# A change to a kernel

A Trainium2 kernel in raw Bass. Each change is traced through the code before it is run; then its result is given, and at the end why.

## The inputs

From the reference program:

~~~python
D_MODEL = 1024
BATCH = 1
SEQ = 512
DEPTH = 2
N_A = DEPTH // 2
N_B = DEPTH - N_A
N_DENSE = (DEPTH + 1) // 2
N_MOE = DEPTH // 2
POOL_WINDOWS = (2, 4, 8, 16)
N_POOL_GROUPS = len(POOL_WINDOWS)
GW = D_MODEL // N_POOL_GROUPS
HEAD_DIM = 64
N_HEADS = D_MODEL // HEAD_DIM
Q_BLOCK = 128
D_FF = 2816
N_EXPERTS = 8
TOP_K = 2
D_FF_EXPERT = 3584
EXPERT_BLOCK = 128
RMS_EPS = 1e-6
kernel_name = "yoco_pool_stickbreak_moe_trunk"
_drawn_inputs = setup_inputs
def setup_inputs(seed: int = 0) -> dict:
    key = jax.random.key(seed)
    ks = jax.random.split(key, 16)
    f32 = jnp.float32
    def nrm(k, shape, fan_in):
        return jax.random.normal(k, shape, f32) * (fan_in ** -0.5)
    def gain(k, shape):
        return 1.0 + 0.02 * jax.random.normal(k, shape, f32)
    return {
        "x": jax.random.normal(ks[0], (BATCH, SEQ, D_MODEL), f32),
        "g_mix": gain(ks[1], (DEPTH, D_MODEL)),
        "g_ffn": gain(ks[2], (DEPTH, D_MODEL)),
        "pool_w": nrm(ks[3], (N_A, N_POOL_GROUPS, GW, GW), GW),
        "pool_scale": gain(ks[4], (N_A, D_MODEL)),
        "g_kv": gain(ks[5], (D_MODEL,)),
        "w_kv": nrm(ks[6], (D_MODEL, 2 * D_MODEL), D_MODEL),
        "w_q": nrm(ks[7], (N_B, D_MODEL, D_MODEL), D_MODEL),
        "w_o": nrm(ks[8], (N_B, D_MODEL, D_MODEL), D_MODEL),
        "ffn_in": nrm(ks[9], (N_DENSE, D_MODEL, 2 * D_FF), D_MODEL),
        "ffn_out": nrm(ks[10], (N_DENSE, D_FF, D_MODEL), D_FF),
        "w_router": nrm(ks[11], (N_MOE, D_MODEL, N_EXPERTS), D_MODEL),
        "moe_in": nrm(ks[12], (N_MOE, N_EXPERTS, D_MODEL, 2 * D_FF_EXPERT), D_MODEL),
        "moe_out": nrm(ks[13], (N_MOE, N_EXPERTS, D_FF_EXPERT, D_MODEL), D_FF_EXPERT),
        "g_final": gain(ks[14], (D_MODEL,)),
    }
def setup_inputs(seed=0):
    import zlib
    import numpy as np
    out = dict(_drawn_inputs(seed))
    spreads = {}
    factors = {'g_kv': 3.289, 'g_final': 2.86}
    for name, (base, spread) in spreads.items():
        noise = np.random.default_rng([zlib.crc32(name.encode()), seed]).standard_normal(out[name].shape)
        drawn = base * np.exp(spread * noise) if base else spread * noise
        out[name] = __import__('jax').numpy.asarray(drawn.astype(out[name].dtype))
    for name, factor in factors.items():
        out[name] = (out[name] * factor).astype(out[name].dtype)
    return out
~~~

## The kernel

This version passes the check below. Parts that the changes do not touch are left out, as marked.

~~~python
from contextlib import ExitStack
import concourse.bass as bass
from concourse import mybir
F32 = mybir.dt.float32
F32R = mybir.dt.float32r
I32 = mybir.dt.int32
U32 = mybir.dt.uint32
ALU = mybir.AluOpType
ACT = mybir.ActivationFunctionType
AX_X = mybir.AxisListType.X
P = 128
def trunk(nc, x, g_mix, g_ffn, pool_w, pool_scale, g_kv, w_kv, w_q, w_o, ffn_in, ffn_out,
          w_router, moe_in, moe_out, g_final, out):
    _, T, D = x.shape
    DT, TT = D // P, T // P
    NG, GW = pool_w.shape[1], pool_w.shape[2]
    WINDOWS = (2, 4, 8, 16)
    FF = ffn_out.shape[1]
    NE, FE = moe_out.shape[1], moe_out.shape[2]
    HD = 64
    NH = D // HD
    EPS = 1e-6
    RING = 4
    SUB = 2048
    CW = SUB // DT
    AHEAD = 3
    F_TILES = FF // P
    F_HALF = (12, F_TILES - 12)
    S_POOL = 0
    S_FFN = 1
    S_IN = (S_FFN, S_FFN + F_HALF[0] + 8)
    S_OUT = (S_FFN + F_HALF[0], S_FFN + F_TILES + 8)
    S_K = S_FFN + F_TILES + 16
    S_V = S_K + 4
    S_Q = S_V + 4
    S_O = S_Q + 4
    S_MOE = S_O + 4
    NT = 144
    MAX_EXTRA = (2 * T - 1) // NT
    MAX_TASKS = NE + MAX_EXTRA
    FE_TILES = FE // P
    SUBS_IN = FE_TILES
    Q_OUT = D // 256
    SUBS_OUT = Q_OUT * 4
    FS = FE_TILES // 4
    SUBS_TASK = SUBS_IN + SUBS_OUT
    assert SUBS_TASK % RING == 0 and SUBS_IN % RING == 0
    with ExitStack() as ctx:
        base = 16512
        place = [base]
        def at(name, shape, dt, offset):
            return nc.alloc_sbuf_tensor_at(name, shape, dt, offset=offset)
        def take(nbytes):
            o = place[0]
            place[0] += nbytes
            return o
# ... lines 57 to 59 left out
        o_big = take(12 * T * 4 * 2)
        o_tmp = take(5 * T * 4)
        o_const = place[0]
# ... lines 63 to 72 left out
        PAD = WINDOWS[-1]
# ... lines 74 to 76 left out
        KT = at("KT", [P, DT, T], F32, o_big)
        QT = at("QT", [P, DT, T], F32, o_big + 16384)
        V = at("V", [P, TT, D], F32, o_big + 32768)
        SEG = {0: 0, 1: 512, 3: 896, 2: 1024}
        HC = 1280
        E = at("E", [P, 2, HC], F32, o_tmp)
# ... lines 83 to 86 left out
        def const(name, shape, dt=F32):
            n = 4
            for s in shape[1:]:
                n *= s
            return at(name, shape, dt, take((n + 31) // 32 * 32))
        NV = 6 * DT
        gains_in = at("gains_in", [NV, P], F32, o_tmp)
        gains = const("gains", [P, NV])
# ... lines 95 to 105 left out
        SLOTS = 2 * P
        o_pick = o_big
        pick = at("pick", [P, TT, SLOTS], F32, o_pick)
# ... lines 109 to 111 left out
        x_sel = at("x_sel", [P, 2, DT, NT], F32R, o_xT)
        hid = at("hid", [P, 2, FE_TILES, NT], F32R, o_xT + 2 * DT * NT * 4)
        o_yT = o_xT + 2 * (DT + FE_TILES) * NT * 4
        yT = at("yT", [P, 2, 2, SLOTS], F32, o_yT)
        assert o_yT + 4 * SLOTS * 4 <= o_big
        gate_s = at("gate_s", [P, 2, 2, NT], F32, o_tmp)
        up_s = at("up_s", [P, 2, 2, NT], F32, o_tmp + 4 * NT * 4)
        y_s = at("y_s", [P, 2, 2, NT], F32, o_tmp + 8 * NT * 4)
        TC = MAX_TASKS + 1
        o_t = [o_tmp]
        def table(name, shape, dt=F32):
            n = 4
            for k in shape[1:]:
                n *= k
            a = at(name, shape, dt, o_t[0])
            o_t[0] += (n + 31) // 32 * 32
            return a
        logits, top_v = table("logits", [P, TT, NE]), table("top_v", [P, TT, NE])
        top_i, top_f = table("top_i", [P, TT, NE], U32), table("top_f", [P, TT, NE])
        first, second = table("first", [P, TT, NE]), table("second", [P, TT, NE])
        chosen, gate_e = table("chosen", [P, TT, NE]), table("gate_e", [P, TT, NE])
        rank, row_e = table("rank", [P, TT, NE]), table("row_e", [P, TT, NE])
        gates = table("gates", [P, 4, TT])
        cnt = table("cnt", [P, NE])
        extra = table("extra", [P, 3, NE])
        cum = table("cum", [P, 4, NE + 4])
        before = table("before", [P, NE])
        n_f = table("n_f", [P, 1])
        is_mine = table("is_mine", [P, TC, NE])
        is_past = table("is_past", [P, 2, TC - NE, NE])
        start = table("start", [P, TC, NE])
        e_f = table("e_f", [P, TC])
        wide = table("wide", [P, TT, TC, NE])
        assert o_t[0] <= o_const
        pos = const("pos", [P, TT, TC])
        row_gate = const("row_gate", [P, TT, TC, 2])
        task_e = const("task_e", [P, TC], I32)
        n_tasks_i = const("n_tasks_i", [P, 1], I32)
        slot_iota = const("slot_iota", [P, NT])
        e_iota = const("e_iota", [P, NE])
        row0 = const("row0", [P, TT])
        spare_row = const("spare_row", [P, 2])
# ... lines 154 to 157 left out
        info = const("info", [P, 2, 2])
        info_t = const("info_t", [P, 2])
        info_row = const("info_row", [P, 2], I32)
        ss = const("ss", [P, TT])
        primed = const("primed", [P, 7])
        wait_holder = const("wait_holder", [P, 1])
        y2_dram = nc.dram_tensor("y2_dram", (2 * T + SLOTS, D), F32, kind="Internal").ap()
        y2_in = at("y2_in", [P, TT, 2, D], F32, o_xT)
        sq_out = at("sq_out", [P, 2, D], F32, o_xT + TT * 2 * D * 4)
        psum = ctx.enter_context(nc.psum_tensor("psum", [P, 8, T], F32))
        assert place[0] <= nc.sbuf_usable_end, place[0]
        def sem(name):
            return ctx.enter_context(nc.semaphore(name))
# ... lines 171 to 184 left out
        hp_step = sem("hp_step")
# ... lines 186 to 197 left out
        gap_ready, gap_exp, chosen_ready, ranks_done, tables_ready = (
            sem("gap_ready"), sem("gap_exp"), sem("chosen_ready"), sem("ranks_done"), sem("tables_ready"))
        cleared = sem("cleared")
        pick_ready, sel_done, sel_hi, sel_lo, info_done, info_ready = (
            sem("pick_ready"), sem("sel_done"), sem("sel_hi"), sem("sel_lo"), sem("info_done"),
            sem("info_ready"))
        g_half, g_summed, g_silu, u_half, u_summed, m_ready, mh_hi, mh_lo = (
            sem("g_half"), sem("g_summed"), sem("g_silu"), sem("u_half"), sem("u_summed"),
            sem("m_ready"), sem("mh_hi"), sem("mh_lo"))
        y_half, yT_ready, y_turned, y_kept, rows_stored = (
            sem("y_half"), sem("yT_ready"), sem("y_turned"), sem("y_kept"), sem("rows_stored"))
        y2_landed, sum_step, ss_ready, root_end, out_ready = (
            [sem(f"y2_landed{k}") for k in range(TT)], sem("sum_step"), sem("ss_ready"), sem("root_end"), sem("out_ready"))
        G_MIX, G_FFN, G_SCALE, G_KV = 0, 16, 32, 40
        def load(sp, c, dst, src, I=0):
            if not (isinstance(I, int) and c + 4 * I < RING):
                sp.wait_ge(lo_ready, c + 4 * I - RING + 1)
            sp.dma_start(dst, src).then_inc(raw_landed[c % RING], 16)
        def split_hi(act, c, I=0):
            act.wait_ge(raw_landed[c % RING], 16 * (c // RING + I + 1))
            if not (isinstance(I, int) and c + 4 * I < RING):
                act.wait_ge(w_used, c + 4 * I - RING + 1)
            act.activation(w_hi[:, c % RING, :], raw[:, c % RING, :], ACT.Copy).then_inc(hi_ready, 1)
        def split_lo(dve, c, I=0):
            dve.wait_ge(hi_ready, c + 4 * I + 1)
            dve.tensor_tensor(w_lo[:, c % RING, :], raw[:, c % RING, :],
                              w_hi[:, c % RING, :].bitcast(F32), ALU.subtract).then_inc(lo_ready, 1)
        def product(pe, o, whi, wlo, hi, lo, start, stop):
            pe.matmul(o, whi, hi, start=start, stop=False)
            pe.matmul(o, whi, lo, start=False, stop=False)
            return pe.matmul(o, wlo, hi, start=False, stop=stop)
        def w_tile(c, k, f, n=CW):
            s = slice(k * n + f * P, k * n + f * P + P)
            return w_hi[:, c % RING, s], w_lo[:, c % RING, s]
        def in_columns(w, c0, n=CW):
            return w.rearrange("(k p) n -> p k n", p=P)[:, :, c0:c0 + n]
        def sub3(c, k, n):
            return raw[:, c % RING, 0:k * n].rearrange("p (k n) -> p k n", k=k)
        def column_done(eng, c, f, I=0):
            eng.wait_ge(w_used if f else half_done, c + 4 * I + 1)
        def column_done_q(eng, m, I):
            eng.wait_ge(w_used if m % 2 else half_done, S_Q + m // 2 + I + 1)
        PAIRS = FE_TILES // 2
        C2 = S_MOE + SUBS_IN
        def task_loop(eng, body):
            eng.wait_ge(tables_ready, 1)
            n_tasks = eng.value_load(n_tasks_i[0:1, 0:1], min_val=NE, max_val=MAX_TASKS)
            with eng.Fori(0, MAX_TASKS) as t:
                with eng.If(t < n_tasks):
                    body(t)
            return n_tasks
        def head_z(h):
            return psum[:, 3 * (h % 2):3 * (h % 2) + 3, :].rearrange("p b t -> p (b t)")[:, 0:HC]
        block = ctx.enter_context(nc.Block())
        @block.sync
        def _(sp):
            for t in range(TT):
                sp.dma_start(x_in[:, t, :], x[0, t * P:(t + 1) * P, :]).then_inc(x_landed[t], 16)
            c = S_POOL
            load(sp, c, sub3(c, DT, GW), in_columns(pool_w[0].rearrange("g c n -> (g c) n"), 0))
# ... lines 258 to 275 left out
            def task_loads(t, e):
                w1 = moe_in[0][bass.ds(e, 1)].rearrange("a (k p) n -> p (a k) n", p=P)
                w2 = moe_out[0][bass.ds(e, 1)].rearrange("a (f p) n -> p (a f) n", p=P)
                T11 = t * (SUBS_TASK // RING)
                with sp.Fori(0, PAIRS // 2) as i:
                    for j in range(4):
                        c = S_MOE + j
                        load(sp, c, sub3(c, DT, CW),
                             w1[:, :, bass.ds(4 * P * i + ((j % 2) * FE + (j // 2) * CW), CW)], T11 + i)
                with sp.Fori(0, Q_OUT) as q:
                    for j in range(4):
                        load(sp, C2 + j, sub3(C2 + j, FS, CW),
                             w2[:, j * FS:(j + 1) * FS, bass.ds(CW * q, CW)], T11 + q)
            with sp.Fori(0, NE) as t:
                task_loads(t, t)
            sp.wait_ge(tables_ready, 1)
            n_tasks = sp.value_load(n_tasks_i[0:1, 0:1], min_val=NE, max_val=MAX_TASKS)
            with sp.Fori(NE, MAX_TASKS) as t:
                with sp.If(t < n_tasks):
                    task_loads(t, sp.value_load(task_e[0:1, bass.ds(t, 1)], min_val=0, max_val=NE - 1))
            for j in range(AHEAD):
                load(sp, S_MOE + j, raw[:, (S_MOE + j) % RING, 0:8], ffn_in[0, 0:P, 0:8], n_tasks * (SUBS_TASK // RING))
            sp.wait_ge(rows_stored, 32 * n_tasks + 32)
            sp.wait_ge(sel_lo, DT * n_tasks + DT)
            for k in range(TT):
                sp.dma_start(y2_in[:, k, :, :], y2_dram[2 * k * P:2 * (k + 1) * P, :]
                             .rearrange("(p two) d -> p two d", two=2)).then_inc(y2_landed[k], 16)
            for k in range(TT):
                sp.wait_ge(out_ready, k + 1)
                sp.dma_start(out[0, k * P:(k + 1) * P, :], x2_rows[:, k, :]).then_inc(stored, 16)
            sp.wait_ge(stored, 16 * TT)
        @block.gpsimd
        def _(pool):
# ... lines 309 to 342 left out
            pool.iota(e_iota[:, :], pattern=[[1, NE]], base=0, channel_multiplier=0, **f).then_inc(cleared, 1)
            pool.iota(row0[:, :], pattern=[[2 * P, TT]], base=1, channel_multiplier=2, **f).then_inc(cleared, 1)
            pool.iota(spare_row[:, :], pattern=[[P, 2]], base=2 * T + 1, channel_multiplier=1,
                      **f).then_inc(cleared, 1)
# ... lines 347 to 349 left out
            pool.wait_ge(o_added, DT)
            pool.memset(pick[:, :, NT:], 0.0).then_inc(cleared, 1)
            pool.memset(yT[:, :, :, NT:], 0.0).then_inc(cleared, 1)
            for h in range(2):
                c = slice(h * (D // 2), (h + 1) * (D // 2))
                pool.dma_start(g_row[:, c], g_final[c].partition_broadcast(P)).then_inc(rows_stored, 16)
            def task(t):
                with pool.Fori(0, PAIRS // 2) as i:
                    for p in range(2):
                        n = PAIRS * t + 2 * i + p
                        place_ = bass.ds(4 * i + 2 * p, 2)
                        pool.wait_ge(m_ready, n + 3)
                        pool.tensor_copy(hid[:, 0, place_, :], up_s[:, p, :, :]).then_inc(mh_hi, 1)
                        pool.wait_ge(mh_hi, n + 1)
                        pool.tensor_tensor(hid[:, 1, place_, :], up_s[:, p, :, :],
                                           hid[:, 0, place_, :].bitcast(F32), ALU.subtract).then_inc(mh_lo, 1)
                pool.wait_ge(y_kept, 4 * t + 6)
                pool.tensor_tensor(wait_holder[:, :], eps[:, :], eps[:, :], ALU.add)
                for b, n in enumerate((P, NT - P)):
                    pool.indirect_dma_start(
                        out=y2_dram[:, :],
                        out_offset=bass.IndirectOffsetOnAxis(ap=info_row[0:n, b:b + 1].bitcast(U32), axis=0),
                        in_=y_rows[0:n, b, :], in_offset=None).then_inc(rows_stored, 16)
            for k in range(2):
                pool.memset(ss[:, k:k + 1], 0.0).then_inc(mh_lo, 1)
# ... lines 375 to 383 left out
            def square(n, d):
                if d >= 2:
                    act.wait_ge(acc_step, 6 * (n - 1) + max(1, d - 2))
                elif n > 1:
                    act.wait_ge(sq_summed, n - 1)
                act.activation(tmp[:, d % 2, :], xT[:, d, :], ACT.Square).then_inc(sq_ready, 1)
            def root(n):
                act.wait_ge(sq_summed, n)
                act.activation(tmp[:, 2, :], psum[:, 0, :], ACT.Sqrt, bias=eps[:, :],
                               scale=1.0 / D).then_inc(root_ready, 1)
            def h_round(n):
                for d in range(DT):
                    act.wait_ge(hf_ready, DT * (n - 1) + d + 1)
                    act.activation(hT_hi[:, d, :], tmp[:, 3 + d % 2, :], ACT.Copy).then_inc(h_hi, 1)
# ... lines 398 to 419 left out
            def hidden(c, F, I):
                column_done(act, c, F % 2, I)
                if F >= 2 or not isinstance(I, int):
                    act.wait_ge(hm_ready, F + 4 * I - 1)
                act.activation(tmp[:, F % 2, :], psum[:, F % 2, :], ACT.Silu).then_inc(sil_ready, 1)
            def hidden_round(F, I, place_):
                act.wait_ge(hm_ready, F + 4 * I + 1)
                act.activation(place_, tmp[:, 3 + F % 2, :], ACT.Copy).then_inc(hid_hi_ready, 1)
# ... lines 428 to 438 left out
                def pair(p, I):
                    c = S_IN[half] + 2 * p + AHEAD
                    split_hi(act, c, I)
                    for f in range(2):
                        hidden(c - AHEAD, f0 + 2 * p + f, I)
                    split_hi(act, c + 1, I)
                    for f in range(2):
                        hidden_round(f0 + 2 * p + f, I, hid_hi[:, bass.ds(2 * p + f + 4 * I, 1), :]
                                     .rearrange("p a t -> p (a t)"))
# ... lines 448 to 480 left out
            def keep_q(m, I=0):
                column_done_q(act, m, I)
                act.activation(QT[:, bass.ds(m + 2 * I, 1), :].rearrange("p a t -> p (a t)"), psum[:, 7 if m else 6, :],
                               ACT.Copy, scale=HD ** -0.5).then_inc(proj_kept, 1)
# ... lines 485 to 487 left out
            def softplus_part(h, I):
                n, first_uses = h + 4 * I, isinstance(I, int) and h < 2
                act.wait_ge(z_done, n + 1)
                if not first_uses:
                    act.wait_ge(av_done, n - 1)
                e = E[:, h % 2, :]
                act.activation(e, head_z(h), ACT.Abs).then_inc(abs_ready, 1)
                act.wait_ge(abs_ready, n + 1)
                act.activation(e, e, ACT.Exp, scale=-1.0).then_inc(exp_ready, 1)
                act.wait_ge(exp_ready, n + 1)
                act.activation(e, e, ACT.Ln, bias=1.0).then_inc(ln_ready, 1)
            def weights(h, I):
                act.wait_ge(c_done, h + 4 * I + 1)
                act.activation(E[:, h % 2, :], head_z(h), ACT.Exp).then_inc(a_ready, 1)
            def o_round(p, I):
                act.wait_ge(av_done, 2 * p + 4 * I + 2)
                act.activation(oT_hi[:, bass.ds(p + 2 * I, 1), :].rearrange("p a t -> p (a t)"), psum[:, 6, :],
                               ACT.Copy).then_inc(o_hi_ready, 1)
# ... lines 506 to 537 left out
            def keep_x2(d):
                act.wait_ge(x2_turned, d + 1)
                act.activation(x2_rows[:, :, d * P:(d + 1) * P], psum[:, 6 + d % 2, :].rearrange("p (t f) -> p t f", t=TT),
                               ACT.Copy).then_inc(x2_kept, 1)
# ... lines 542 to 556 left out
            def select(t):
                for k in range(DT):
                    act.wait_ge(sel_done, DT * t + k + 1)
                    act.activation(x_sel[:, 0, k, :], psum[:, k % 4, 0:NT], ACT.Copy,
                                   scale=gains[:, G_FFN + DT + k:G_FFN + DT + k + 1]).then_inc(sel_hi, 1)
            select(0)
            def task(t):
                T11 = t * (SUBS_TASK // RING)
                with act.Fori(0, PAIRS // 2) as i:
                    for p in range(2):
                        n = PAIRS * t + 2 * i + p
                        c = S_MOE + 2 * p
                        split_hi(act, c + AHEAD, T11 + i)
                        column_done(act, c, 1, T11 + i)
                        act.wait_ge(m_ready, n + 1)
                        act.activation(gate_s[:, p, :, :], psum[:, 0:2, NT:2 * NT], ACT.Copy).then_inc(g_half, 1)
                        split_hi(act, c + 1 + AHEAD, T11 + i)
                        act.wait_ge(g_summed, n + 2)
                        act.activation(gate_s[:, p, :, :], gate_s[:, p, :, :], ACT.Silu).then_inc(g_silu, 1)
                        column_done(act, c + 1, 1, T11 + i)
                        act.wait_ge(mh_lo, n + 1)
                        act.activation(up_s[:, p, :, :], psum[:, 2:4, NT:2 * NT], ACT.Copy).then_inc(u_half, 1)
                for q in range(Q_OUT):
                    for j in range(4):
                        split_hi(act, C2 + 4 * q + j + AHEAD, T11)
                    column_done(act, C2 + 4 * q + 3, 1, T11)
                    b = 4 + 2 * (q % 2)
                    if q >= 2:
                        act.wait_ge(yT_ready, 4 * t + q - 1)
                    act.activation(y_s[:, q % 2, :, :], psum[:, b:b + 2, NT:2 * NT], ACT.Copy).then_inc(y_half, 1)
                select(t + 1)
# ... lines 588 to 598 left out
        def _(dve):
            steps = [0]
            def chained(i):
                steps[0] += 1
                i.then_inc(hp_step, 1)
                dve.wait_ge(hp_step, steps[0])
# ... lines 605 to 634 left out
            def add_squares(n, d):
                dve.wait_ge(sq_ready, DT * (n - 1) + d + 1)
                if d == 1:
                    i = dve.tensor_tensor(tmp[:, 2, :], tmp[:, 0, :], tmp[:, 1, :], ALU.add)
                else:
                    dve.wait_ge(acc_step, 6 * (n - 1) + d - 1)
                    i = dve.tensor_tensor(tmp[:, 2, :], tmp[:, 2, :], tmp[:, d % 2, :], ALU.add)
                i.then_inc(acc_step, 1)
            def rstd(n):
                dve.wait_ge(root_ready, n)
                dve.reciprocal(tmp[:, 2, :], tmp[:, 2, :]).then_inc(rstd_ready, 1)
                dve.wait_ge(rstd_ready, n)
            def normed(o, d, g):
                return dve.scalar_tensor_tensor(o, xT[:, d, :], gains[:, g + d:g + d + 1],
                                                tmp[:, 2, :], ALU.mult, ALU.mult)
            def h_minus(n, d):
                dve.wait_ge(h_hi, DT * n + d + 1)
                dve.tensor_tensor(hT_lo[:, d, :], tmp[:, 3 + d % 2, :], hT_hi[:, d, :].bitcast(F32),
                                  ALU.subtract).then_inc(h_lo, 1)
            def norm_tiles(n, g):
                for d in range(DT):
                    if d >= 2:
                        dve.wait_ge(h_lo, DT * n + d - 1)
                    normed(tmp[:, 3 + d % 2, :], d, g).then_inc(hf_ready, 1)
                    if d:
                        h_minus(n, d - 1)
                h_minus(n, DT - 1)
# ... lines 662 to 673 left out
            for half in range(2):
                nf = F_HALF[half]
                def pair(p, I):
                    c = S_IN[half] + 2 * p + AHEAD
                    split_lo(dve, c, I)
                    F = f0 + 2 * p
# ... lines 680 to 726 left out
            def softplus(h, I):
                n = h + 4 * I
                dve.wait_ge(ln_ready, n + 1)
                e, hi = E[:, h % 2, :], sp_hi[:, :]
                dve.scalar_tensor_tensor(e, head_z(h), 0.0, e, ALU.max, ALU.add).then_inc(sp_ready, 1)
                if h or not isinstance(I, int):
                    dve.wait_ge(c_done, n)
                dve.wait_ge(sp_ready, n + 1)
                dve.tensor_copy(hi, e).then_inc(sph_ready, 1)
                dve.wait_ge(sph_ready, n + 1)
                dve.tensor_tensor(sp_lo[:, :], e, hi.bitcast(F32), ALU.subtract).then_inc(spl_ready, 1)
            def o_minus(p, I):
                dve.wait_ge(o_hi_ready, p + 2 * I + 1)
                q = bass.ds(p + 2 * I, 1)
                flat = lambda a: a.rearrange("p a t -> p (a t)")
                dve.tensor_tensor(flat(oT_lo[:, q, :]), psum[:, 6, :], flat(oT_hi[:, q, :]).bitcast(F32),
                                  ALU.subtract).then_inc(o_lo_ready, 1)
            softplus(0, 0)
            softplus(1, 0)
# ... lines 746 to 759 left out
            for d in range(DT):
                column_done(dve, S_O + d // 2, d % 2)
                dve.tensor_tensor(xT[:, d, :], xT[:, d, :], psum[:, d % 4, :], ALU.add).then_inc(o_added, 1)
                if d % 2 and d >= 3:
                    split_lo(dve, S_MOE + (d - 3) // 2)
# ... lines 765 to 775 left out
            chained(i)
            dve.tensor_tensor(gates[:, 0, :], top_v[:, :, 1], top_v[:, :, 0], ALU.subtract).then_inc(gap_ready, 1)
            chained(dve.tensor_copy(top_f[:, :, :], top_i[:, :, :]))
            for t in range(TT):
                dve.tensor_scalar(first[:, t, :], e_iota[:, :], top_f[:, t, 0:1], None, ALU.is_equal)
                i = dve.tensor_scalar(second[:, t, :], e_iota[:, :], top_f[:, t, 1:2], None, ALU.is_equal)
            chained(i)
            dve.tensor_tensor(chosen[:, :, :], first[:, :, :], second[:, :, :], ALU.add).then_inc(chosen_ready, 1)
            def picks(table_, t):
                for k in range(TT):
                    slot = table_[:, k, bass.ds(t, 1)]
                    dve.tensor_scalar(pick[:, k, 0:NT], slot_iota[:, :], slot, None, ALU.is_equal)
                    i = dve.tensor_scalar(pick_r[:, k, :], slot_iota[:, :], slot, rstd_tok[:, k:k + 1],
                                          ALU.is_equal, ALU.mult)
                i.then_inc(pick_ready, 1)
            FAR = 8192.0
            dve.wait_ge(ranks_done, 1)
            chained(dve.scalar_tensor_tensor(rank[:, :, :], psum[:, 4, 0:TT * NE].rearrange("p (t e) -> p t e", e=NE),
                                             FAR, chosen[:, :, :], ALU.add, ALU.mult))
            chained(dve.tensor_scalar(rank[:, :, :], rank[:, :, :], -FAR, None, ALU.add))
            chained(dve.tensor_copy(cnt[:, :], psum[:, 4, 64:64 + NE]))
            dve.wait_ge(cleared, 7)
            picks(rank, 0)
            dve.wait_ge(gap_exp, 1)
            chained(dve.tensor_scalar(gates[:, 0, :], gates[:, 1, :], 1.0, None, ALU.add))
            chained(dve.reciprocal(gates[:, 2, :], gates[:, 0, :]))
            chained(dve.tensor_tensor(gates[:, 3, :], gates[:, 1, :], gates[:, 2, :], ALU.mult))
            for t in range(TT):
                i = dve.tensor_scalar(gate_e[:, t, :], second[:, t, :], gates[:, 3, t:t + 1], None, ALU.mult)
            chained(i)
            for t in range(TT):
                dve.scalar_tensor_tensor(gate_e[:, t, :], first[:, t, :], gates[:, 2, t:t + 1], gate_e[:, t, :],
                                         ALU.mult, ALU.add)
                i = dve.tensor_scalar(row_e[:, t, :], second[:, t, :], row0[:, t:t + 1], None, ALU.add)
            chained(i)
            ks = range(1, (T - 1) // NT + 1)
            chained(dve.tensor_scalar(extra[:, 0, :], cnt[:, :], float(NT), None, ALU.is_gt))
            for k in ks[1:]:
                chained(dve.scalar_tensor_tensor(extra[:, (k - 1) % 3, :], cnt[:, :], float(k * NT),
                                                 extra[:, (k - 2) % 3, :], ALU.is_gt, ALU.add))
            ex = extra[:, (ks[-1] - 1) % 3, :]
            chained(dve.memset(cum[:, :, :], 0.0))
            chained(dve.tensor_copy(cum[:, 0, 4:], ex))
            for r in range(3):
                chained(dve.tensor_tensor(cum[:, r + 1, 4:], cum[:, r, 4:], cum[:, r, 4 - 2 ** r:4 - 2 ** r + NE],
                                          ALU.add))
            upto = cum[:, 3, 4:]
            chained(dve.tensor_tensor(before[:, :], upto, ex, ALU.subtract))
            dve.tensor_scalar(n_f[:, :], cum[:, 3, 3 + NE:4 + NE], float(NE), None, ALU.add)
            XT = TC - NE
            for j in range(XT):
                dve.tensor_scalar(is_past[:, 0, j, :], upto, float(j), None, ALU.is_le)
                dve.tensor_scalar(is_past[:, 1, j, :], before[:, :], float(j), None, ALU.is_le)
                i = dve.tensor_scalar(start[:, NE + j, :], before[:, :], float(NT), float(1 - (1 + j) * NT),
                                      ALU.mult, ALU.add)
# ... lines 831 to 835 left out
            def over_tasks(a):
                return a[:, :, :].unsqueeze(2).to_broadcast([P, TT, TC, NE])
            def over_tokens(a):
                return a[:, :, :].unsqueeze(1).to_broadcast([P, TT, TC, NE])
            chained(dve.tensor_reduce(e_f[:, NE:], is_past[:, 0, :, :], AX_X, ALU.add))
            chained(dve.tensor_copy(e_f[:, 0:NE], e_iota[:, :]))
            chained(dve.tensor_scalar(e_f[:, :], e_f[:, :], float(NE - 1), None, ALU.min))
            chained(dve.tensor_copy(task_e[:, :], e_f[:, :]))
            chained(dve.tensor_copy(n_tasks_i[:, :], n_f[:, :]))
            chained(dve.tensor_tensor(wide[:, :, :, :], over_tasks(rank), over_tokens(start), ALU.add))
            chained(dve.tensor_tensor(wide[:, :, :, :], wide[:, :, :, :], over_tokens(is_mine), ALU.mult))
            chained(dve.tensor_reduce(pos[:, :, :], wide[:, :, :, :], AX_X, ALU.add))
            chained(dve.tensor_scalar(pos[:, :, :], pos[:, :, :], -1.0, None, ALU.add))
            for n, a in enumerate((row_e, gate_e)):
                chained(dve.tensor_tensor(wide[:, :, :, :], over_tasks(a), over_tokens(is_mine), ALU.mult))
                chained(dve.tensor_reduce(row_gate[:, :, :, n], wide[:, :, :, :], AX_X, ALU.add))
            dve.memset(primed[:, 0:1], 0.0).then_inc(tables_ready, 1)
            for k, first_count in enumerate((m_ready, m_ready, y_kept, y_kept, g_summed, u_summed)):
                dve.memset(primed[:, k + 1:k + 2], 0.0).then_inc(first_count, 1)
            dve.wait_ge(g_summed, 1)
            def select(t):
                for k in range(DT):
                    dve.wait_ge(sel_hi, DT * t + k + 1)
                    dve.scalar_tensor_tensor(x_sel[:, 1, k, :], psum[:, k % 4, 0:NT],
                                             gains[:, G_FFN + DT + k:G_FFN + DT + k + 1],
                                             x_sel[:, 0, k, :].bitcast(F32), ALU.mult, ALU.subtract).then_inc(sel_lo, 1)
            def keep_rows(t, q):
                dve.wait_ge(y_turned, 4 * t + q + 1)
                b = 4 + 2 * (q % 2)
                cols = slice(q * CW, (q + 1) * CW)
                dve.tensor_scalar(y_rows[:, 0, cols], psum[:, b, 0:CW], info[:, 0, 1:2], None, ALU.mult)
                dve.tensor_scalar(y_rows[0:NT - P, 1, cols], psum[0:NT - P, b, CW:2 * CW],
                                  info[0:NT - P, 1, 1:2], None, ALU.mult).then_inc(y_kept, 1)
            select(0)
            def task(t):
                T11 = t * (SUBS_TASK // RING)
                dve.wait_ge(info_done, t + 1)
                dve.wait_ge(y_kept, 4 * t + 2)
                dve.tensor_copy(info[:, :, :], psum[:, 5, 0:4].rearrange("p (a b) -> p a b", a=2)).then_inc(info_ready, 1)
                with dve.Fori(0, PAIRS // 2) as i:
                    for p in range(2):
                        n = PAIRS * t + 2 * i + p
                        c = S_MOE + 2 * p
                        split_lo(dve, c + AHEAD, T11 + i)
                        dve.wait_ge(g_half, n + 1)
                        dve.tensor_tensor(gate_s[:, p, :, :], gate_s[:, p, :, :], psum[:, 0:2, 0:NT],
                                          ALU.add).then_inc(g_summed, 1)
                        split_lo(dve, c + 1 + AHEAD, T11 + i)
                        dve.wait_ge(u_half, n + 1)
                        dve.tensor_tensor(up_s[:, p, :, :], up_s[:, p, :, :], psum[:, 2:4, 0:NT],
                                          ALU.add).then_inc(u_summed, 1)
                        dve.wait_ge(g_silu, n + 1)
                        dve.wait_ge(u_summed, n + 2)
                        dve.tensor_tensor(up_s[:, p, :, :], up_s[:, p, :, :], gate_s[:, p, :, :],
                                          ALU.mult).then_inc(m_ready, 1)
                dve.wait_ge(rows_stored, 32 * t + 32)
                dve.wait_ge(info_ready, 3 * t + 1)
                dve.scalar_tensor_tensor(info_t[:, :], info[:, :, 0], 0.0, spare_row[:, :],
                                         ALU.is_equal, ALU.mult).then_inc(info_ready, 1)
                dve.wait_ge(info_ready, 3 * t + 2)
                dve.scalar_tensor_tensor(info_row[:, :], info[:, :, 0], -1.0, info_t[:, :],
                                         ALU.add, ALU.add).then_inc(info_ready, 1)
                for q in range(Q_OUT):
                    for j in range(4):
                        split_lo(dve, C2 + 4 * q + j + AHEAD, T11)
                        if j == 1 and q:
                            keep_rows(t, q - 1)
                        if j == 1 and q == 0:
                            picks(pos, t + 1)
                    dve.wait_ge(y_half, 4 * t + q + 1)
                    b = 4 + 2 * (q % 2)
                    dve.tensor_tensor(yT[:, q % 2, :, 0:NT], y_s[:, q % 2, :, :], psum[:, b:b + 2, 0:NT],
                                      ALU.add).then_inc(yT_ready, 1)
                select(t + 1)
                keep_rows(t, Q_OUT - 1)
            task_loop(dve, task)
            def finish(k):
                dve.wait_ge(root_end, k + 1)
                chained(dve.reciprocal(ss[:, k:k + 1], ss[:, k:k + 1]))
                dve.scalar_tensor_tensor(x2_rows[:, k, :], x2_rows[:, k, :], ss[:, k:k + 1], g_row[:, :],
                                         ALU.mult, ALU.mult).then_inc(out_ready, 1)
            for k in range(TT):
                dve.wait_ge(y2_landed[k], 16)
                dve.tensor_tensor(y2_in[:, k, 0, :], y2_in[:, k, 0, :], y2_in[:, k, 1, :],
                                  ALU.add).then_inc(sum_step, 1)
                dve.wait_ge(sum_step, 2 * k + 1)
                dve.tensor_tensor(x2_rows[:, k, :], x2_rows[:, k, :], y2_in[:, k, 0, :], ALU.add).then_inc(sum_step, 1)
                if k:
                    finish(k - 1)
            finish(TT - 1)
        @block.tensor
        def _(pe):
# ... lines 928 to 948 left out
            def norm(n):
                pe.wait_ge(acc_step, 6 * n)
                pe.matmul(psum[:, 0, :], ones[:, :], tmp[:, 2, :], start=True, stop=False)
                pe.wait_ge(sq_ready, DT * n)
                pe.matmul(psum[:, 0, :], ones[:, :], tmp[:, 1, :], start=False, stop=True).then_inc(sq_summed, 1)
# ... lines 954 to 965 left out
            for half in range(2):
                nf = F_HALF[half]
                def pair(p, I):
                    for u in range(2):
                        c = S_IN[half] + 2 * p + u
                        pe.wait_ge(lo_ready, c + 4 * I + 1)
                        for f in range(2):
                            F = f0 + 2 * p + f
# ... lines 974 to 988 left out
                for q in range(4):
                    for s in range(2):
# ... lines 991 to 994 left out
                        for dd in range(2):
# ... lines 996 to 998 left out
                            for f in range(nf // 2):
                                F = s * (nf // 2) + f
# ... lines 1001 to 1037 left out
            def q_part(m, half):
                c = S_Q + m // 2
                if half == 0:
                    pe.wait_ge(lo_ready, c + 1)
                    pe.wait_ge(proj_kept, 3 * DT + max(m - 1, 0) + (m > 1))
                for k in range(4 * half, 4 * half + 4):
                    if m == 0:
                        pe.wait_ge(h_lo, 3 * DT + k + 1)
                    i = product(pe, psum[:, 7 if m else 6, :], *w_tile(c, k, m % 2), hT_hi[:, k, :],
                                hT_lo[:, k, :], k == 0, k == DT - 1)
                if half:
                    i.then_inc(w_used if m % 2 else half_done, 1)
# ... lines 1050 to 1123 left out
            i.then_inc(ranks_done, 1)
            def select(t):
                pe.wait_ge(pick_ready, t + 1)
                for k in range(DT):
                    if k >= 4:
                        pe.wait_ge(sel_lo, DT * t + k - 3)
                    for u in range(TT):
                        i = pe.matmul(psum[:, k % 4, 0:NT], x2_rows[:, u, k * P:(k + 1) * P], pick_r[:, u, :],
                                      start=u == 0, stop=u == TT - 1)
                    i.then_inc(sel_done, 1)
            pe.wait_ge(x2_kept, DT)
            select(0)
            def two(o, c, k, f, x, start_, stop_):
                wh, wl = w_tile(c, k, f)
                both = o.rearrange("p (a n) -> p a n", a=2)
                if stop_:
                    pe.matmul(o[:, 0:NT], wl, x[:, 0, :], start=False, stop=False, skip_group_check=True)
                    return pe.matmul(both, wh, x, start=False, stop=True, skip_group_check=True)
                pe.matmul(both, wh, x, start=start_, stop=False, skip_group_check=True)
                return pe.matmul(o[:, 0:NT], wl, x[:, 0, :], start=False, stop=False, skip_group_check=True)
            def turn(t, q):
                pe.wait_ge(yT_ready, 4 * t + q + 1)
                b = 4 + 2 * (q % 2)
                for part in range(2):
                    for dd in range(2):
                        o = (2 * part + dd) * P
                        i = pe.transpose(psum[:, b, o:o + P], yT[:, q % 2, dd, part * P:(part + 1) * P], ident[:, :])
                i.then_inc(y_turned, 1)
            def task(t):
                T11 = t * (SUBS_TASK // RING)
                pe.wait_ge(sel_lo, DT * t + DT)
                for part in range(2):
                    for u in range(TT):
                        i = pe.matmul(psum[:, 5, 2 * part:2 * part + 2], pick[:, u, part * P:(part + 1) * P],
                                      row_gate[:, u, bass.ds(t, 1), :].rearrange("p a b -> p (a b)"),
                                      start=u == 0, stop=u == TT - 1)
                i.then_inc(info_done, 1)
                with pe.Fori(0, PAIRS // 2) as i_:
                    for p in range(2):
                        n = PAIRS * t + 2 * i_ + p
                        for u in range(2):
                            c = S_MOE + 2 * p + u
                            pe.wait_ge(lo_ready, c + 4 * (T11 + i_) + 1)
                            pe.wait_ge(u_summed if u else g_summed, n + 1)
                            for f in range(2):
                                for k in range(DT):
                                    i = two(psum[:, 2 * u + f, 0:2 * NT], c, k, f, x_sel[:, :, k, :], k == 0, k == DT - 1)
                                i.then_inc(w_used if f else half_done, 1)
                pe.wait_ge(info_ready, 3 * t + 1)
                for q in range(Q_OUT):
                    pe.wait_ge(y_kept, 4 * t + q + 1)
                    for j in range(4):
                        c = C2 + 4 * q + j
                        pe.wait_ge(lo_ready, c + 4 * T11 + 1)
                        if q == 0:
                            pe.wait_ge(mh_lo, PAIRS * t + 2 + (FS * (j + 1) + 1) // 2)
                        for dd in range(2):
                            for f in range(FS):
                                i = two(psum[:, 4 + 2 * (q % 2) + dd, 0:2 * NT], c, f, dd, hid[:, :, FS * j + f, :],
                                        j == 0 and f == 0, j == 3 and f == FS - 1)
                            i.then_inc(w_used if dd else half_done, 1)
                        if j == 0 and q:
                            turn(t, q - 1)
                pe.wait_ge(g_summed, PAIRS * t + PAIRS + 1)
                pe.wait_ge(u_summed, PAIRS * t + PAIRS + 1)
                select(t + 1)
                turn(t, Q_OUT - 1)
            task_loop(pe, task)
_OUTS = [((1, 512, 1024), "float32")]
_INS = ["x", "g_mix", "g_ffn", "pool_w", "pool_scale", "g_kv", "w_kv", "w_q", "w_o", "ffn_in", "ffn_out",
        "w_router", "moe_in", "moe_out", "g_final"]
def kernel(**inputs):
# ... lines 1196 to 1201 left out
    for name in _INS:
        a = _np.ascontiguousarray(inputs[name])
        arrays[f"in_{name}_dram"] = a
        args.append(nc.dram_tensor(f"in_{name}_dram", a.shape, _mybir.dt.from_np(a.dtype), kind="ExternalInput").ap())
    for i, (shape, dtype) in enumerate(_OUTS):
        dt = _mybir.dt.from_np(_np.dtype(dtype))
        args.append(nc.dram_tensor(f"out_{i}_dram", shape, dt, kind="ExternalOutput").ap())
# ... lines 1209 to 1212 left out
~~~

## The check

Each version is built for the chip and then run in the instruction-level simulator with its race detector on. The run must end, and the outputs must be finite and agree with the reference within bounds. A version can fail by a data race, a semaphore race, a deadlock, NaN or inf, wrong values, a read of memory that it has not written, or a refusal by the build. The simulator fills memory that was never written with NaN and refuses most reads of bytes that still belong to an earlier tile.

## Change 1, to the kernel above

~~~diff
--- before.py
+++ after.py
@@ -288,7 +288,7 @@
                              w2[:, j * FS:(j + 1) * FS, bass.ds(CW * q, CW)], T11 + q)
             with sp.Fori(0, NE) as t:
                 task_loads(t, t)
-            sp.wait_ge(tables_ready, 1)
+            sp.wait_ge(tables_ready, 2)
             n_tasks = sp.value_load(n_tasks_i[0:1, 0:1], min_val=NE, max_val=MAX_TASKS)
             with sp.Fori(NE, MAX_TASKS) as t:
                 with sp.If(t < n_tasks):
@@ -796,18 +796,6 @@
             chained(dve.tensor_copy(cnt[:, :], psum[:, 4, 64:64 + NE]))
             dve.wait_ge(cleared, 7)
             picks(rank, 0)
-            dve.wait_ge(gap_exp, 1)
-            chained(dve.tensor_scalar(gates[:, 0, :], gates[:, 1, :], 1.0, None, ALU.add))
-            chained(dve.reciprocal(gates[:, 2, :], gates[:, 0, :]))
-            chained(dve.tensor_tensor(gates[:, 3, :], gates[:, 1, :], gates[:, 2, :], ALU.mult))
-            for t in range(TT):
-                i = dve.tensor_scalar(gate_e[:, t, :], second[:, t, :], gates[:, 3, t:t + 1], None, ALU.mult)
-            chained(i)
-            for t in range(TT):
-                dve.scalar_tensor_tensor(gate_e[:, t, :], first[:, t, :], gates[:, 2, t:t + 1], gate_e[:, t, :],
-                                         ALU.mult, ALU.add)
-                i = dve.tensor_scalar(row_e[:, t, :], second[:, t, :], row0[:, t:t + 1], None, ALU.add)
-            chained(i)
             ks = range(1, (T - 1) // NT + 1)
             chained(dve.tensor_scalar(extra[:, 0, :], cnt[:, :], float(NT), None, ALU.is_gt))
             for k in ks[1:]:
@@ -821,7 +809,29 @@
                                           ALU.add))
             upto = cum[:, 3, 4:]
             chained(dve.tensor_tensor(before[:, :], upto, ex, ALU.subtract))
-            dve.tensor_scalar(n_f[:, :], cum[:, 3, 3 + NE:4 + NE], float(NE), None, ALU.add)
+            chained(dve.tensor_scalar(n_f[:, :], cum[:, 3, 3 + NE:4 + NE], float(NE), None, ALU.add))
+            dve.tensor_copy(n_tasks_i[:, :], n_f[:, :]).then_inc(tables_ready, 1)
+            for k, first_count in enumerate((m_ready, m_ready, y_kept, y_kept, g_summed, u_summed)):
+                dve.memset(primed[:, k + 1:k + 2], 0.0).then_inc(first_count, 1)
+            def select(t):
+                for k in range(DT):
+                    dve.wait_ge(sel_hi, DT * t + k + 1)
+                    dve.scalar_tensor_tensor(x_sel[:, 1, k, :], psum[:, k % 4, 0:NT],
+                                             gains[:, G_FFN + DT + k:G_FFN + DT + k + 1],
+                                             x_sel[:, 0, k, :].bitcast(F32), ALU.mult, ALU.subtract).then_inc(sel_lo, 1)
+            select(0)
+            dve.wait_ge(gap_exp, 1)
+            chained(dve.tensor_scalar(gates[:, 0, :], gates[:, 1, :], 1.0, None, ALU.add))
+            chained(dve.reciprocal(gates[:, 2, :], gates[:, 0, :]))
+            chained(dve.tensor_tensor(gates[:, 3, :], gates[:, 1, :], gates[:, 2, :], ALU.mult))
+            for t in range(TT):
+                i = dve.tensor_scalar(gate_e[:, t, :], second[:, t, :], gates[:, 3, t:t + 1], None, ALU.mult)
+            chained(i)
+            for t in range(TT):
+                dve.scalar_tensor_tensor(gate_e[:, t, :], first[:, t, :], gates[:, 2, t:t + 1], gate_e[:, t, :],
+                                         ALU.mult, ALU.add)
+                i = dve.tensor_scalar(row_e[:, t, :], second[:, t, :], row0[:, t:t + 1], None, ALU.add)
+            chained(i)
             XT = TC - NE
             for j in range(XT):
                 dve.tensor_scalar(is_past[:, 0, j, :], upto, float(j), None, ALU.is_le)
@@ -841,7 +851,6 @@
             chained(dve.tensor_copy(e_f[:, 0:NE], e_iota[:, :]))
             chained(dve.tensor_scalar(e_f[:, :], e_f[:, :], float(NE - 1), None, ALU.min))
             chained(dve.tensor_copy(task_e[:, :], e_f[:, :]))
-            chained(dve.tensor_copy(n_tasks_i[:, :], n_f[:, :]))
             chained(dve.tensor_tensor(wide[:, :, :, :], over_tasks(rank), over_tokens(start), ALU.add))
             chained(dve.tensor_tensor(wide[:, :, :, :], wide[:, :, :, :], over_tokens(is_mine), ALU.mult))
             chained(dve.tensor_reduce(pos[:, :, :], wide[:, :, :, :], AX_X, ALU.add))
@@ -850,15 +859,6 @@
                 chained(dve.tensor_tensor(wide[:, :, :, :], over_tasks(a), over_tokens(is_mine), ALU.mult))
                 chained(dve.tensor_reduce(row_gate[:, :, :, n], wide[:, :, :, :], AX_X, ALU.add))
             dve.memset(primed[:, 0:1], 0.0).then_inc(tables_ready, 1)
-            for k, first_count in enumerate((m_ready, m_ready, y_kept, y_kept, g_summed, u_summed)):
-                dve.memset(primed[:, k + 1:k + 2], 0.0).then_inc(first_count, 1)
-            dve.wait_ge(g_summed, 1)
-            def select(t):
-                for k in range(DT):
-                    dve.wait_ge(sel_hi, DT * t + k + 1)
-                    dve.scalar_tensor_tensor(x_sel[:, 1, k, :], psum[:, k % 4, 0:NT],
-                                             gains[:, G_FFN + DT + k:G_FFN + DT + k + 1],
-                                             x_sel[:, 0, k, :].bitcast(F32), ALU.mult, ALU.subtract).then_inc(sel_lo, 1)
             def keep_rows(t, q):
                 dve.wait_ge(y_turned, 4 * t + q + 1)
                 b = 4 + 2 * (q % 2)
@@ -866,12 +866,19 @@
                 dve.tensor_scalar(y_rows[:, 0, cols], psum[:, b, 0:CW], info[:, 0, 1:2], None, ALU.mult)
                 dve.tensor_scalar(y_rows[0:NT - P, 1, cols], psum[0:NT - P, b, CW:2 * CW],
                                   info[0:NT - P, 1, 1:2], None, ALU.mult).then_inc(y_kept, 1)
-            select(0)
+            def rows_of_slots(t):
+                dve.wait_ge(info_done, t + 1)
+                dve.wait_ge(y_kept, 4 * t + 2)
+                dve.tensor_copy(info[:, :, :], psum[:, 0, 0:4].rearrange("p (a b) -> p a b", a=2)).then_inc(info_ready, 1)
+                dve.wait_ge(rows_stored, 32 * t + 32)
+                dve.wait_ge(info_ready, 3 * t + 1)
+                dve.scalar_tensor_tensor(info_t[:, :], info[:, :, 0], 0.0, spare_row[:, :],
+                                         ALU.is_equal, ALU.mult).then_inc(info_ready, 1)
+                dve.wait_ge(info_ready, 3 * t + 2)
+                dve.scalar_tensor_tensor(info_row[:, :], info[:, :, 0], -1.0, info_t[:, :],
+                                         ALU.add, ALU.add).then_inc(info_ready, 1)
             def task(t):
                 T11 = t * (SUBS_TASK // RING)
-                dve.wait_ge(info_done, t + 1)
-                dve.wait_ge(y_kept, 4 * t + 2)
-                dve.tensor_copy(info[:, :, :], psum[:, 5, 0:4].rearrange("p (a b) -> p a b", a=2)).then_inc(info_ready, 1)
                 with dve.Fori(0, PAIRS // 2) as i:
                     for p in range(2):
                         n = PAIRS * t + 2 * i + p
@@ -888,19 +895,13 @@
                         dve.wait_ge(u_summed, n + 2)
                         dve.tensor_tensor(up_s[:, p, :, :], up_s[:, p, :, :], gate_s[:, p, :, :],
                                           ALU.mult).then_inc(m_ready, 1)
-                dve.wait_ge(rows_stored, 32 * t + 32)
-                dve.wait_ge(info_ready, 3 * t + 1)
-                dve.scalar_tensor_tensor(info_t[:, :], info[:, :, 0], 0.0, spare_row[:, :],
-                                         ALU.is_equal, ALU.mult).then_inc(info_ready, 1)
-                dve.wait_ge(info_ready, 3 * t + 2)
-                dve.scalar_tensor_tensor(info_row[:, :], info[:, :, 0], -1.0, info_t[:, :],
-                                         ALU.add, ALU.add).then_inc(info_ready, 1)
                 for q in range(Q_OUT):
                     for j in range(4):
                         split_lo(dve, C2 + 4 * q + j + AHEAD, T11)
                         if j == 1 and q:
                             keep_rows(t, q - 1)
                         if j == 1 and q == 0:
+                            rows_of_slots(t)
                             picks(pos, t + 1)
                     dve.wait_ge(y_half, 4 * t + q + 1)
                     b = 4 + 2 * (q % 2)
@@ -1149,15 +1150,18 @@
                         o = (2 * part + dd) * P
                         i = pe.transpose(psum[:, b, o:o + P], yT[:, q % 2, dd, part * P:(part + 1) * P], ident[:, :])
                 i.then_inc(y_turned, 1)
+            def slot_info(t):
+                pe.wait_ge(g_summed, PAIRS * t + PAIRS + 1)
+                pe.wait_ge(tables_ready, 2)
+                for part in range(2):
+                    for u in range(TT):
+                        i = pe.matmul(psum[:, 0, 2 * part:2 * part + 2], pick[:, u, part * P:(part + 1) * P],
+                                      row_gate[:, u, bass.ds(t, 1), :].rearrange("p a b -> p (a b)"),
+                                      start=u == 0, stop=u == TT - 1)
+                i.then_inc(info_done, 1)
             def task(t):
                 T11 = t * (SUBS_TASK // RING)
                 pe.wait_ge(sel_lo, DT * t + DT)
-                for part in range(2):
-                    for u in range(TT):
-                        i = pe.matmul(psum[:, 5, 2 * part:2 * part + 2], pick[:, u, part * P:(part + 1) * P],
-                                      row_gate[:, u, bass.ds(t, 1), :].rearrange("p a b -> p (a b)"),
-                                      start=u == 0, stop=u == TT - 1)
-                i.then_inc(info_done, 1)
                 with pe.Fori(0, PAIRS // 2) as i_:
                     for p in range(2):
                         n = PAIRS * t + 2 * i_ + p
@@ -1169,7 +1173,6 @@
                                 for k in range(DT):
                                     i = two(psum[:, 2 * u + f, 0:2 * NT], c, k, f, x_sel[:, :, k, :], k == 0, k == DT - 1)
                                 i.then_inc(w_used if f else half_done, 1)
-                pe.wait_ge(info_ready, 3 * t + 1)
                 for q in range(Q_OUT):
                     pe.wait_ge(y_kept, 4 * t + q + 1)
                     for j in range(4):
@@ -1184,6 +1187,8 @@
                             i.then_inc(w_used if dd else half_done, 1)
                         if j == 0 and q:
                             turn(t, q - 1)
+                        if j == 0 and q == 0:
+                            slot_info(t)
                 pe.wait_ge(g_summed, PAIRS * t + PAIRS + 1)
                 pe.wait_ge(u_summed, PAIRS * t + PAIRS + 1)
                 select(t + 1)
~~~

### Trace

1. The hunks, in order.
 - SP: `wait_ge(tables_ready, 1)` becomes 2, before the loads of `n_tasks_i` and `task_e`.
 - DVE: the `gap_exp` wait and the `gates`, `gate_e`, `row_e` block leave their place after `picks(rank, 0)`.
 - DVE: `n_f` becomes chained. `n_tasks_i` is copied there and raises `tables_ready`. The six `primed` memsets, `select` and `select(0)` move there, followed by the `gates`/`gate_e`/`row_e` block.
 - DVE: the late `n_tasks_i` copy, late memsets, late `select(0)` and `wait_ge(g_summed, 1)` go.
 - DVE: the info copy, `info_t` and `info_row` move into `rows_of_slots(t)`, called at q=0, j=1. It reads PSUM bank 0 instead of 5.
 - PE: the info matmuls move into `slot_info(t)`, called after j=0 of q=0, into bank 0, behind `g_summed` and `tables_ready` 2. `wait_ge(info_ready, 3 * t + 1)` goes.

2. `tables_ready`. The DVE raises it to 1 at the `n_tasks_i` copy and to 2 at the `primed[:, 0:1]` memset. `task_loop` still waits for 1 on ACT, Pool, DVE and PE, then reads `n_tasks_i`. The copy carries the increment and follows a chained `n_f`, so the value has landed. SP reads `task_e` after 2, by which time the chained copy to `task_e` is complete. Both increments come from one engine in order. No fault in the counts.

3. Can `select(0)` on the DVE hang in its new place? It waits `sel_hi` 1..8. ACT raises that after `sel_done`, which PE raises after `pick_ready` 1 and `x2_kept`. `picks(rank, 0)` precedes it on the DVE, and from k=4 PE needs `sel_lo` 1..4, which the DVE gives as it goes. ACT's part between `gap_ready` and `select(0)` is partly left out, but `gap_ready` was raised well before. Nothing printed forms a cycle.

4. What does value 1 of `tables_ready` now release? Formerly it meant every table was finished. Now it means only that `n_tasks_i` and the DVE's work before it are. The first writes of ACT's `task(0)` deserve addresses.
 - `gate_s = at("gate_s", [P, 2, 2, NT], F32, o_tmp)`: half p=0 takes 2·144·4 = 1152 bytes, o_tmp+0 to o_tmp+1152.
 - The tables start at the same place, `o_t = [o_tmp]`, and each [P, 4, 8] table takes 128 bytes: `logits` 0, `top_v` 128, `top_i` 256, `top_f` 384, `first` 512, `second` 640, `chosen` 768, `gate_e` 896, `rank` 1024 to 1152, `row_e` 1152 to 1280.
 So `gate_s[:, 0]` covers `first`, `second`, `gate_e` and `rank` in full.

5. Is the DVE still using those tables when ACT may write `gate_s[:, 0]`? After `select(0)` the DVE waits `gap_exp`, reads `second` and `first`, writes and rereads `gate_e`, then reads `rank` in `over_tasks(rank)` and `gate_e` in the last `over_tasks(a)`. All of this is now after `tables_ready` 1 and after the `sel_lo` increments.

6. Does anything in ACT's path wait for that later work? For t=0, i=0, p=0, n=0:
 - `task_loop` needs `tables_ready` 1: given early.
 - `split_hi(act, c + AHEAD, ...)` for S_MOE+3 needs its load and `w_used` S_MOE. SP's load needs `lo_ready` S_MOE, and `task_loads(t, t)` for the first NE tasks stands before SP's `tables_ready` wait. Both come from earlier phases.
 - `column_done(act, c, 1, ...)` needs `w_used` S_MOE+1, from PE.
 - `act.wait_ge(m_ready, n + 1)` needs 1, and the moved memsets have already raised `m_ready` to 2.
 Then `act.activation(gate_s[:, p, :, :], psum[:, 0:2, NT:2 * NT], ACT.Copy)` writes.

7. PE's side of `w_used` S_MOE+1: `task_loop` needs `tables_ready` 1; `sel_lo` DT = 8 comes from the moved `select(0)`; `lo_ready` S_MOE+1 comes from the `split_lo(dve, S_MOE + (d - 3) // 2)` at d=3; `g_summed` n+1 = 1 comes from the moved memset. Formerly the info matmuls stood here too; now `tables_ready` 2 is awaited only in `slot_info`, after the whole pair loop. So no edge runs from the DVE's table reads to ACT's write. The DVE's last increments seen by ACT or PE are those of `select(0)`, all before the table block.

8. How close in time? PE needs 2·8·2 = 32 matmuls for the first gate tile, while the DVE has dozens of small chained operations plus several over `wide` of 4·TC·8 elements. With MAX_EXTRA = 1023 // 144 = 7, TC is 16 and each `wide` pass covers 512 elements. The two spans are of similar order, so an overwrite of `rank` or `gate_e` before its last read is plausible, which would also give wrong rows and gates. The overview of the Trainium skill states that engines run in parallel unless a semaphore stands between them, and that unsynced access to the same memory is a hazard. The pair is unordered on any schedule.

9. How far does the overwrite go before the DVE catches up? ACT next waits `g_summed` n+2 = 2, which only the DVE's `task(0)` gives, after all tables. `split_hi` of c+1+AHEAD writes only the weight ring. So `up_s` (o_tmp+2304 on) and `y_s` are not written early. The conflict is limited to bytes 0 to 1152.

10. `slot_info` in bank 0: it waits `g_summed` 14t+15, that is the primed 1 plus all 14(t+1) sums, so bank 0's gate columns have been read by the DVE, and by ACT earlier through `g_half`. The next writer of bank 0 is PE `select(t + 1)`, which waits `pick_ready` t+2; the DVE raises that in `picks(pos, t + 1)`, after the copy in `rows_of_slots`. Ordered both ways.

11. Deadlock at q=0: the DVE does `split_lo` for C2+3 and C2+4, then waits `info_done`. C2+4 needs `w_used` C2+1, from PE's j=0, and `slot_info` follows directly. `lo_ready` for j=0 exists already. `pick` is overwritten only after `info_done`. `y_kept` 4t+2 is met by two primed plus 4t. `keep_rows` of task t−1 has finished with `info` once `y_kept` reaches that count, and Pool's scatter of `info_row` is covered by `rows_stored` 32t+32. The removed PE wait on `info_ready` guarded bank 5, which no longer holds info.

12. Weighing: the semaphore counts and the bank move hold up. The early release does not: ACT's first copy into `gate_s[:, 0]` and the DVE's use of `first`, `second`, `gate_e` and `rank` share bytes, and no wait orders them. Wrong values could follow, but the detector should meet the unordered pair first. The forecast is a data race in SBUF between ACT and DVE.

Verdict before the run: it fails with a data race (chance of passing: 4 in 100).

### Result

The version failed with a data race.

~~~text
RaceCondition: Single-core race (core 0)
WRITE(gate_s_89) without proper synchronization with prior op READ(first_96) which is DVE instruction #351, but this WRITE is only synchronized with DVE instructions through #343.
Prior Instruction I-2434 : DVE TensorScalarPtr wait:S[hp_step]>=28 out=[dt.float32@gate_e_99_set:[[32, 128], [1, 8]]] in=[dt.float32@first_96_set:[[32, 128], [1, 8]], dt.float32@gates_102_set+8:[[16, 128], [1, 1]], dt.float32@gate_e_99_set:[[32, 128], [1, 8]]] op0=AluOpType.mult reverse0=False op1=AluOpType.add reverse1=False apply_transpose=False is_tensor_scalar_addr=False is_scalar_tensor_tensor=True is_tensor_tensor_scan=False negate_second_output=False 
Current Instruction I-1467 : ACT Activation wait:S[m_ready]>=R[Activation_tmp_1464] out=[dt.float32@gate_s_89_set:[[576, 128], [1, 288]]] in=[dt.float32@psum_set+144:[[4096, 128], [512, 2], [1, 144]], 0, 1, 0] func=ActivationFunctionType.Copy  update:S[g_half]++1
~~~

## Trying a fix

Steps 4 to 7 found it. DVE #351 is the t=0 product reading `first` into `gate_e`; seven operations before it reach back to #343, the last of `select(0)`. ACT's `gate_s` copy needs `tables_ready` 2, while its weight rounding may stay early.

~~~diff
--- before.py
+++ after.py
@@ -569,4 +569,5 @@
                         split_hi(act, c + AHEAD, T11 + i)
                         column_done(act, c, 1, T11 + i)
+                        act.wait_ge(tables_ready, 2)
                         act.wait_ge(m_ready, n + 1)
                         act.activation(gate_s[:, p, :, :], psum[:, 0:2, NT:2 * NT], ACT.Copy).then_inc(g_half, 1)
~~~

Value 2 comes from the memset behind the last chained table reduction, so every DVE table read precedes ACT's first `gate_s` write; `up_s` and `y_s` come later still. The DVE's printed table block waits only for `gap_exp` and its own steps, so no cycle appears. ACT still rounds a weight tile before the wait. The residual risk is a hidden fault in the bank 0 move or in left-out lines, but the counts there hold. Chance of passing: 90 in 100.

The patched version passed the check.

The pass shows that it is enough for ACT's first `gate_s` copy to follow the table block, and shows no second fault in the simulator; the patched version was not run on a chip. The patch cures the fault. It gives up the overlap of that one copy, and of the weight rounding behind it, with the tables, while PE's first matmuls stay early. By the printed code the same wait once before ACT's pair loop would also do (not run), but would hold back one more weight rounding.

## Why change 1 failed

The rule that decides the case is that bytes two engines share need a semaphore between the last read and the next write, and that a count releases only what was finished when it was raised. In the earlier passing kernel the one `tables_ready` increment followed the last table reduction, so the same overlap of bytes was safe.

The rule comes from the message and the code. The Trainium skill's big-picture page calls unsynchronised concurrent access a real hazard.

On a chip, table values can be lost, depending on timing (not run).

The trace in hindsight. The forecast was right. Steps 4 to 7 decided it and hold, and step 9 bounds the damage correctly.

Step 8's "of similar order" was a guess about time; the verdict did not need it. The pass of the patched version, which keeps `slot_info` in bank 0 and the moved `rows_of_slots`, supports steps 10 and 11 in the simulator. Step 3 rested partly on left-out ACT lines; that pass also supports it.

To carry over. When a "ready" increment is moved earlier, list every buffer its waiters may then read or write, by byte address. Where the raising engine still writes those bytes after the new increment, or still reads bytes that a waiter writes, check that another wait orders the two accesses, as `g_summed` does for `up_s`.
